# A change to a kernel

A Trainium2 kernel in Tile for eight cores. Each change is traced through the code before it is run; then its result is given, and at the end why.

## The inputs

From the reference program:

~~~python
D_MODEL = 1024
BATCH = 1
SEQ = 2048
DEPTH = 2
CHUNK = 64
HEAD_DIM = 64
ROPE_THETA = 10000.0
EPS = 1e-6
NEG_INF = -1e30
A_Q_HEADS = 8
A_KV_HEADS = 2
A_WINDOW = 128
A_WIN_CHUNKS = A_WINDOW // CHUNK
B_HEADS = 8
B_PREV_CHUNKS = 8
B_MAX_REL = 128
C_HEADS = 8
C_V_DIM = 2 * HEAD_DIM
Q_BLOCK = 128
A_Q = A_Q_HEADS * HEAD_DIM
A_KV = A_KV_HEADS * HEAD_DIM
A_W = A_Q
B_W = B_HEADS * HEAD_DIM
EVEN_IN = A_Q + 2 * A_KV + A_W + 4 * B_W
EVEN_MIX = A_W + B_W
C_QK = C_HEADS * 2 * HEAD_DIM
C_W = C_HEADS * C_V_DIM
ODD_IN = 2 * C_QK + 2 * C_W
N_EVEN = (DEPTH + 1) // 2
N_ODD = DEPTH // 2
EVEN_SIZES = (A_Q, A_KV, A_KV, A_W, B_W, B_W, B_W, B_W)
kernel_name = "chunk_causal_hybrid_swa_relbias_diffattn"
_drawn_inputs = setup_float32
def setup_float32(seed: int = 0) -> dict:
    key = jax.random.key(0)
    ks = jax.random.split(key, 24)
    f32 = jnp.float32
    def gain(k, shape):
        return jnp.ones(shape, f32) + 0.02 * jax.random.normal(k, shape, f32)
    return {
        "x": jax.random.normal(ks[0], (BATCH, SEQ, D_MODEL), f32),
        "ev_norm": gain(ks[1], (N_EVEN, D_MODEL)),
        "ev_w_in": jax.random.normal(ks[2], (N_EVEN, D_MODEL, EVEN_IN), f32) * D_MODEL ** -0.5,
        "ev_w_out": jax.random.normal(ks[3], (N_EVEN, EVEN_MIX, D_MODEL), f32) * EVEN_MIX ** -0.5,
        "ev_a_q_norm": gain(ks[4], (N_EVEN, HEAD_DIM)),
        "ev_a_k_norm": gain(ks[5], (N_EVEN, HEAD_DIM)),
        "ev_a_sinks": jax.random.normal(ks[6], (N_EVEN, A_Q_HEADS), f32),
        "ev_b_q_norm": gain(ks[7], (N_EVEN, HEAD_DIM)),
        "ev_b_k_norm": gain(ks[8], (N_EVEN, HEAD_DIM)),
        "ev_b_rel_bias": 0.5 * jax.random.normal(ks[9], (N_EVEN, B_HEADS, 2 * B_MAX_REL + 1), f32),
        "od_norm": gain(ks[10], (N_ODD, D_MODEL)),
        "od_w_in": jax.random.normal(ks[11], (N_ODD, D_MODEL, ODD_IN), f32) * D_MODEL ** -0.5,
        "od_w_out": jax.random.normal(ks[12], (N_ODD, C_W, D_MODEL), f32) * C_W ** -0.5,
        "od_q_norm": gain(ks[13], (N_ODD, HEAD_DIM)),
        "od_k_norm": gain(ks[14], (N_ODD, HEAD_DIM)),
        "od_lambda_q1": 0.1 * jax.random.normal(ks[15], (N_ODD, HEAD_DIM), f32),
        "od_lambda_k1": 0.1 * jax.random.normal(ks[16], (N_ODD, HEAD_DIM), f32),
        "od_lambda_q2": 0.1 * jax.random.normal(ks[17], (N_ODD, HEAD_DIM), f32),
        "od_lambda_k2": 0.1 * jax.random.normal(ks[18], (N_ODD, HEAD_DIM), f32),
        "od_subln": gain(ks[19], (N_ODD, C_V_DIM)),
    }
def setup_float32(seed=0):
    import zlib
    import numpy as np
    out = dict(_drawn_inputs(seed))
    spreads = {}
    factors = {'ev_norm': 8.0,
     'ev_a_q_norm': 8.0,
     'ev_a_k_norm': 8.0,
     'ev_a_sinks': 8.0,
     'ev_b_q_norm': 8.0,
     'ev_b_k_norm': 8.0,
     'ev_b_rel_bias': 2.875,
     'od_norm': 3.695,
     'od_q_norm': 7.012,
     'od_k_norm': 7.223,
     'od_lambda_q1': 2.692,
     'od_lambda_k1': 3.707,
     'od_lambda_q2': 2.876,
     'od_lambda_k2': 5.849,
     'od_subln': 8.0}
    for name, (base, spread) in spreads.items():
        noise = np.random.default_rng([zlib.crc32(name.encode()), seed]).standard_normal(out[name].shape)
        drawn = base * np.exp(spread * noise) if base else spread * noise
        out[name] = __import__('jax').numpy.asarray(drawn.astype(out[name].dtype))
    for name, factor in factors.items():
        out[name] = (out[name] * factor).astype(out[name].dtype)
    return out
def setup_inputs():
    return {k: jnp.asarray(v).astype(jnp.bfloat16) for k, v in setup_float32(0).items()}
~~~

## The kernel

This version passes the check below.

~~~python
import math
import numpy as np
import concourse.bass as bass
import concourse.tile as tile
from concourse import mybir
from concourse.masks import make_identity
F32 = mybir.dt.float32
F16 = mybir.dt.float16
BF16 = mybir.dt.bfloat16
ACT = mybir.ActivationFunctionType
ALU = mybir.AluOpType
AX = mybir.AxisListType
S, D, P, NT = 2048, 1024, 128, 16
EPS = 1e-6
BIG = 60000.0
GROUPS = [list(range(8))]
EVEN_OFF = dict(aq=0, ak=512, av=640, ag=768, bq=1280, bk=1792, bv=2304, bg=2816)
def input_shard_spec():
    eight = ("core_a", "core_b", "hbm")
    return {
        "ev_a_sinks": (None, eight),
        "ev_b_rel_bias": (None, eight, None),
    }
def _tables():
    inv = 1.0 / (10000.0 ** (np.arange(0, 64, 2, dtype=np.float32) / np.float32(64)))
    ang = np.arange(S, dtype=np.float32)[:, None] * inv[None, :].astype(np.float32)
    cos, sin = np.cos(ang).astype(np.float32), np.sin(ang).astype(np.float32)
    tok = lambda a: np.ascontiguousarray(a.reshape(NT, P, 32).transpose(1, 0, 2))
    ch = np.arange(S) // 64
    oh16 = (ch[None, :] % 16 == np.arange(16)[:, None]).astype(np.float32)
    oh32 = (ch[None, :] == np.arange(32)[:, None]).astype(np.float32)
    qa = np.zeros((16, S), np.float32)
    qb = np.zeros((32, S), np.float32)
    for t in range(NT):
        for cq in (2 * t, 2 * t + 1):
            cols = slice(cq * 64, cq * 64 + 64)
            okA = {(cq - j) % 16 for j in range(3)}
            okB = {(cq - j) % 16 for j in range(9)}
            for j in range(16):
                qa[j, cols] = 0.0 if j in okA else -BIG
                qb[j, cols] = 0.0 if j in okB else -BIG
            for c in range(2 * t - 8, 2 * t - 2):
                qb[16 + c % 16, cols] = 1.0
    qc = np.where(np.arange(32)[:, None] <= ch[None, :], 0.0, -BIG).astype(np.float32)
    auxA = np.stack([qa, oh16 * BIG], 1)
    auxB = np.stack([qb, np.concatenate([oh16 * BIG, oh16], 0)], 1)
    auxC = np.zeros((64, 2, S), np.float32)
    auxC[0, 1] = 1.0
    auxC[1:33] = np.stack([qc, oh32 * BIG], 1)
    return tok(cos), tok(sin), auxA.astype(np.float16), auxB.astype(np.float16), auxC.astype(np.float16)
def kernel(tc, ins, outs):
    nc = tc.nc
    out = outs[0]
    cos_np, sin_np, auxA_np, auxB_np, auxC_np = _tables()
    cos_d = nc.inline_tensor(cos_np, name="cos_tab")
    sin_d = nc.inline_tensor(sin_np, name="sin_tab")
    auxA_d = nc.inline_tensor(auxA_np, name="aux_a")
    auxB_d = nc.inline_tensor(auxB_np, name="aux_b")
    auxC_d = nc.inline_tensor(auxC_np, name="aux_c")
    lam_init = 0.8 - 0.6 * math.exp(-0.3)
    V, A, G, PE = nc.vector, nc.scalar, nc.gpsimd, nc.tensor
    pid = nc.partition_id()
    from contextlib import ExitStack
    with ExitStack() as es:
        es.enter_context(nc.allow_non_contiguous_dma(reason="small gathers"))
        es.enter_context(nc.allow_low_precision(reason="fp16 operands"))
        cst = es.enter_context(tc.tile_pool(name="cst", bufs=1))
        wk = es.enter_context(tc.tile_pool(name="wk", bufs=3))
        sm = es.enter_context(tc.tile_pool(name="sm", bufs=6))
        l1s = ExitStack()
        l1p = l1s.enter_context(tc.tile_pool(name="l1p", bufs=1))
        es.enter_context(tc.manual_schedule(engines={mybir.EngineType.PE, mybir.EngineType.Activation, mybir.EngineType.DVE, mybir.EngineType.Pool}))
        xo = cst.tile([P, 2, D], BF16, name="xo")
        nc.sync.dma_start(out=xo[:, 0, :], in_=ins["x"][0, bass.ds(pid * 128, 128), :])
        g1 = cst.tile([P, D], BF16, name="g1", tag="gd")
        A.dma_start(out=g1[:], in_=ins["ev_norm"][0].partition_broadcast(P))
        nc.sync.dma_start(out=xo[:, 1, :], in_=ins["x"][0, bass.ds(pid * 128 + 1024, 128), :])
        mhalf = cst.tile([P, 4], F32, name="mhalf")
        V.memset(mhalf[:], -0.5)
        warm = cst.tile([P, 1], F32, name="warm")
        A.activation(warm[:], mhalf[:, 0:1], ACT.Exp)
        QKa = l1p.tile([P, 2, S], F16, name="QKa")
        QKb = l1p.tile([P, 2, S], F16, name="QKb")
        V.memset(QKa[64:128], 0.0)
        V.memset(QKb[0:64], 0.0)
        rt2 = []
        def bload(ap1d, n, name):
            t = cst.tile([P, n], BF16, name=name)
            nc.sync.dma_start(out=t[:], in_=ap1d.partition_broadcast(P))
            return t
        gaq = bload(ins["ev_a_q_norm"][0], 64, "gaq")
        gak = bload(ins["ev_a_k_norm"][0], 64, "gak")
        gbq = bload(ins["ev_b_q_norm"][0], 64, "gbq")
        gbk = bload(ins["ev_b_k_norm"][0], 64, "gbk")
        gq2 = bload(ins["od_q_norm"][0], 64, "gq2")
        gk2 = bload(ins["od_k_norm"][0], 64, "gk2")
        cosT = cst.tile([P, NT, 32], F32, name="cosT", tag="yr0")
        sinT = cst.tile([P, NT, 32], F32, name="sinT", tag="yr1")
        nc.sync.dma_start(out=cosT[:], in_=cos_d[:])
        nc.sync.dma_start(out=sinT[:], in_=sin_d[:])
        w1 = cst.tile([P, 8, 512], BF16, name="w1")
        w1v = ins["ev_w_in"][0].rearrange("(k p) n -> p k n", p=P)
        kvh = (pid // 4) * 64
        hq = pid * 64
        secs = [("aq", hq), ("bq", hq), ("ak", kvh), ("bk", hq), ("av", kvh), ("bv", hq), ("ag", hq), ("bg", hq)]
        for j, (nm, off) in enumerate(secs):
            nc.sync.dma_start(out=w1[:, :, j * 64:(j + 1) * 64], in_=w1v[:, :, bass.ds(off + EVEN_OFF[nm], 64)])
        idb = cst.tile([P, P], BF16, name="idb")
        make_identity(nc, idb[:])
        idh = cst.tile([P, P], F16, name="idh")
        V.tensor_copy(idh[:], idb[:])
        QK2 = cst.tile([P, 2, 2, S], F16, name="QK2")
        hT = [cst.tile([P, 1024], F16, name=f"hT{h}") for h in range(2)]
        yT = [cst.tile([P, 8, 128], F16, name=f"yT{h}") for h in range(2)]
        x2 = cst.tile([P, 2, D], F32, name="x2")
        def rms_scale(dst, ssq, inv_n, eps, n):
            t = sm.tile([P, n], F32, name="rms_t", tag=f"rms{n}")
            V.tensor_scalar(t[:], ssq, inv_n, eps, ALU.mult, ALU.add)
            G.tensor_tensor(dst, t[:], mhalf[:, 0:n], ALU.pow)
        def a2a(src, dst):
            with tc.collective(replica_groups=GROUPS, shared_outs=[dst[:]], sems=1) as cc:
                (recv,) = cc.sems
                inc = cc.remote_dma_broadcast_einops(dst[:], src[:], remote_sem=recv, rearrange="R p S c -> S p R c")
                cc.wait_inc(recv, inc, acquire=[dst[:]])
        def gather(src, dst):
            with tc.collective(replica_groups=GROUPS, shared_outs=[dst[:]], sems=1) as cc:
                (recv,) = cc.sems
                inc = cc.remote_dma_broadcast_einops(dst[:], src[:], remote_sem=recv, repeat="R p f -> S p R f")
                cc.wait_inc(recv, inc, acquire=[dst[:]])
        pst = ExitStack()
        ps_ = pst.enter_context(tc.tile_pool(name="ps1", bufs=1, space=bass.MemoryType.PSUM))
        class PS:
            def tile(self, shape, dt, name=None, tag=None):
                tag = tag or name
                return ps_.tile(shape, dt, name=name, tag=tag, bufs={"pj": 2, "S": 2}.get(tag, 1))
        ps = PS()
        hn = {}
        nsq = {}
        def power(h, n):
            if n == 0:
                nsq[h] = (wk.tile([P, D], F16, name="h16", bufs=1), sm.tile([P, 2], F32, name="ss4"))
            h16, ss = nsq[h]
            c = slice(n * 512, (n + 1) * 512)
            A.activation(h16[:, c], x2[:, h, c], ACT.Square, accum_out=ss[:, n:n + 1])
        def norm_a(h):
            h16, ss = nsq[h]
            st_ = sm.tile([P, 1], F32, name="ss2")
            V.tensor_tensor(st_[:], ss[:, 0:1], ss[:, 1:2], ALU.add)
            rs = sm.tile([P, 1], F32, name="rs2")
            rms_scale(rs[:], st_[:], 1.0 / D, EPS, 1)
            hn[h] = (h16, rs)
        def norm_b(src, gain, h):
            h16, rs = hn[h]
            for n in range(2):
                c = slice(n * 512, (n + 1) * 512)
                V.scalar_tensor_tensor(h16[:, c], src[:, c], rs[:], gain[:, c], ALU.mult, ALU.mult)
            hn[h] = h16
        def spread(h, dst, tag="pt", copy=A.copy):
            h16 = hn[h]
            th = ps.tile([P, 8, P], F16, name="thp", tag=tag)
            for k in range(8):
                PE.transpose(th[:, k, :], h16[:, k * P:(k + 1) * P], idh[:])
            for n in range(2):
                copy(hT[h][:, n * 512:(n + 1) * 512], th[:, 4 * n:4 * n + 4].rearrange("p k c -> p (k c)"))
            gather(hT[h], dst)
        hA1 = [cst.tile([P, 8, 1024], F16, name=f"hB{h}", tag=f"xh{h}") for h in range(2)]
        rs0 = []
        for h in range(2):
            ss = sm.tile([P, 1], F32, name="ss2")
            A.activation(hT[h][:], xo[:, h, :], ACT.Square, accum_out=ss[:])
            rs0.append(sm.tile([P, 1], F32, name="rs2"))
            rms_scale(rs0[h][:], ss[:], 1.0 / D, EPS, 1)
        for h in range(2):
            h16 = wk.tile([P, D], F16, name="h16", bufs=1)
            th = ps.tile([P, 8, P], F16, name="thp", tag=("pt", "x")[h])
            for n in range(2):
                c = slice(n * 512, (n + 1) * 512)
                V.scalar_tensor_tensor(h16[:, c], xo[:, h, c], rs0[h][:], g1[:, c], ALU.mult, ALU.mult)
                for k in range(4 * n, 4 * n + 4):
                    PE.transpose(th[:, k, :], h16[:, k * P:(k + 1) * P], idh[:])
                A.copy(hT[h][:, c], th[:, 4 * n:4 * n + 4].rearrange("p k c -> p (k c)"))
            gather(hT[h], hA1[h])
            if h == 0:
                V.memset(QKa[64:65, 0, 0:1], 0.0)
                V.memset(QKb[0:1, 0, 0:1], 0.0)
        nc.sync.dma_start(out=QKa[64:80], in_=auxA_d[:])
        nc.sync.dma_start(out=QKb[0:32], in_=auxB_d[:])
        rel = ins["ev_b_rel_bias"]
        T = nc.dram_tensor("rel_ext", [1, 384], BF16)
        r1 = rel[0, 0:1, :]
        nc.sync.dma_start(out=T[0:1, 0:256], in_=r1[:, 1:257])
        nc.sync.dma_start(out=T[0, 256:383].unsqueeze(1), in_=r1[0, 256:257].partition_broadcast(127))
        biasn = l1p.tile([P, 256], BF16, name="biasn")
        hk = l1p.tile([P, 256], BF16, name="hk")
        cfb = cst.tile([P, 1], BF16, name="cfb")
        V.memset(cfb[:], 1.0)
        nc.sync.dma_start(out=cfb[16:32], in_=r1[0, 256:257].partition_broadcast(16))
        sinkb = cst.tile([P, 1], BF16, name="sinkb")
        nc.sync.dma_start(out=sinkb[:], in_=ins["ev_a_sinks"][0].partition_broadcast(P))
        nc.sync.dma_start(out=hk[:], in_=bass.AP(T[:].tensor, 0, [[1, P], [1, 256]]))
        def rope_tables(gq, gk, nm, pool):
            g = cst.tile([P, 2, 64], F32, name="gt" + nm)
            gn = cst.tile([P, 2, 64], F32, name="gn" + nm)
            V.tensor_scalar(g[:, 0, :], gq[:], 0.125, None, ALU.mult)
            V.tensor_copy(g[:, 1, :], gk[:])
            V.tensor_scalar(gn[:, :, 0:32], g[:, :, 32:64], -1.0, None, ALU.mult)
            V.tensor_copy(gn[:, :, 32:64], g[:, :, 0:32])
            c = pool.tile([P, NT, 2, 64], F32, name="C" + nm)
            s = pool.tile([P, NT, 2, 64], F32, name="Sn" + nm)
            def piece(j, n):
                tab, gg, dst = ((cosT, g, c), (sinT, gn, s))[n]
                V.tensor_tensor(
                    dst[:, :, j, :].rearrange("p t (h d) -> p t h d", h=2),
                    tab[:].unsqueeze(2).to_broadcast([P, NT, 2, 32]),
                    gg[:, j, :].rearrange("p (h d) -> p h d", h=2).unsqueeze(1).to_broadcast([P, NT, 2, 32]),
                    ALU.mult)
            return c, s, [lambda j=j, n=n: piece(j, n) for j in range(2) for n in range(2)]
        C1, S1, pieces = rope_tables(gaq, gak, "1", l1p)
        rt2.extend(rope_tables(gq2, gk2, "2", cst))
        for f in pieces + rt2[2]:
            f()
        gb = cst.tile([P, 2, 64], F32, name="gb")
        V.tensor_scalar(gb[:, 0, :], gbq[:], 0.125, None, ALU.mult)
        V.tensor_copy(gb[:, 1, :], gbk[:])
        sink = cst.tile([P, 1], F32, name="sink")
        nsk = cst.tile([P, 2], F32, name="nsk")
        def biases():
            V.tensor_scalar(QKb[0:32, 0, :], QKb[0:32, 0, :], cfb[0:32], None, ALU.mult)
            V.tensor_copy(biasn[:], hk[:, ::-1])
            V.tensor_copy(sink[:], sinkb[:])
            V.memset(nsk[:], 3.0e38)
            V.tensor_scalar(nsk[:, 0:1], sinkb[:], -1.0, None, ALU.mult)
        w2 = cst.tile([P, 8, 512], BF16, name="w2")
        wo1 = cst.tile([P, 8, D], BF16, name="wo1", tag="wo")
        g2 = cst.tile([P, D], BF16, name="g2", tag="gd")
        sub = cst.tile([P, 1], BF16, name="sub")
        subs = cst.tile([P, 1], F32, name="subs")
        nlam = cst.tile([P, 1], F32, name="nlam")
        lqs = [cst.tile([P, 64], BF16, name="l" + n) for n in ("q1", "k1", "q2", "k2")]
        def late_loads():
            for t, n in zip(lqs, ("q1", "k1", "q2", "k2")):
                nc.sync.dma_start(out=t[:], in_=ins["od_lambda_" + n][0].partition_broadcast(P))
            nc.sync.dma_start(out=sub[:], in_=ins["od_subln"][0].rearrange("(p o) -> p o", o=1))
            V.memset(wo1[:, 0, 0:1], 0.0)
            for h in range(2):
                nc.sync.dma_start(out=wo1[h * 64:h * 64 + 64],
                                  in_=ins["ev_w_out"][0, h * 512:h * 512 + 512, :].rearrange("(r p) n -> p r n", p=64))
            nc.sync.dma_start(out=g2[:], in_=ins["od_norm"][0].partition_broadcast(P))
            w2v = ins["od_w_in"][0].rearrange("(k p) n -> p k n", p=P)
            for j in range(4):
                nc.sync.dma_start(out=w2[:, :, j * 128:(j + 1) * 128], in_=w2v[:, :, bass.ds(pid * 128 + j * 1024, 128)])
            for m in range(2):
                nc.sync.dma_start(out=QK2[64 - 64 * m:128 - 64 * m, m], in_=auxC_d[:])
        lsum = cst.tile([P, 2], F32, name="lsum")
        lexp = cst.tile([P, 2], F32, name="lexp")
        ltmp = cst.tile([P, 2, 64], F32, name="ltmp")
        def lambdas(n):
            if n == 0:
                G.tensor_scalar(subs[:], sub[:], 0.5 * (1.0 - lam_init), None, ALU.mult)
                for j in range(2):
                    G.tensor_tensor(ltmp[:, j], lqs[2 * j][:], lqs[2 * j + 1][:], ALU.mult)
            elif n == 1:
                for j in range(2):
                    A.activation(ltmp[:, j], ltmp[:, j], ACT.Copy, accum_out=lsum[:, j:j + 1])
                A.activation(lexp[:], lsum[:], ACT.Exp)
            else:
                G.tensor_tensor(nlam[:], lexp[:, 1:2], lexp[:, 0:1], ALU.subtract)
                G.tensor_scalar(nlam[:], nlam[:], -lam_init, None, ALU.add)
        yr = []
        V1 = l1p.tile([P, NT, 128], F16, name="V1")
        V2 = cst.tile([P, NT, 130], F16, name="V2")
        V.memset(V2[:, :, 128:130], 1.0)
        SG = cst.tile([P, NT, 128], F16, name="SG")
        hA = [cst.tile([P, 8, 1024], F16, name=f"hA{h}", tag=f"xh{h}") for h in range(2)]
        def qk_norm(pj, eps):
            sq = wk.tile([P, 256], F32, name="sq", bufs=2)
            A.activation(sq[:], pj[:, 0:256], ACT.Square)
            ss = sm.tile([P, 4], F32, name="ss")
            V.tensor_reduce(ss[:], sq[:].rearrange("p (g d) -> p g d", g=4), AX.X, ALU.add)
            rs = sm.tile([P, 4], F32, name="rs")
            rms_scale(rs[:], ss[:], 1.0 / 64, eps, 4)
            qn = wk.tile([P, 4, 64], F32, name="qn", bufs=2)
            V.tensor_tensor(qn[:], pj[:, 0:256].rearrange("p (g d) -> p g d", g=4),
                            rs[:].unsqueeze(2).to_broadcast([P, 4, 64]), ALU.mult)
            return qn
        def put_qk(ps, qk16, dlo, dhi, t):
            tq = ps.tile([P, 2, P], F16, name="tq", tag="x")
            for j in range(2):
                PE.transpose(tq[:, j, :], qk16[:, j * 128:(j + 1) * 128], idh[:])
            c = slice(t * P, (t + 1) * P)
            V.tensor_copy(dlo[0:64, :, c], tq[0:64])
            A.copy(dhi[64:128, :, c], tq[64:128])
        st = {}
        dr = {}
        def live(t):
            return 0 <= t < NT
        def project1(t, ks):
            if not live(t):
                return
            if ks[0] == 0:
                st[t] = dict(pj=ps.tile([P, 512], F32, name="pj"))
            pj = st[t]["pj"]
            for k in ks:
                PE.matmul(pj[:], hA1[t // 8][:, t % 8, k * P:(k + 1) * P], w1[:, k, :], start=(k == 0), stop=(k == 7))
        def squares1(t):
            if not live(t):
                return
            d = st[t]
            d["sq"] = wk.tile([P, 256], F32, name="sq", bufs=2)
            A.activation(d["sq"][:], d["pj"][:, 0:256], ACT.Square)
        def gates1(t):
            if not live(t):
                return
            d = st[t]
            A.activation(V1[:, t, :], d["pj"][:, 256:384], ACT.Copy, scale=0.5)
            d["th"] = wk.tile([P, 128], F32, name="th", bufs=2)
            A.activation(d["th"][:], d["pj"][:, 384:512], ACT.Tanh, scale=0.5)
            ss = sm.tile([P, 4], F32, name="ss")
            V.tensor_reduce(ss[:], d["sq"][:].rearrange("p (g d) -> p g d", g=4), AX.X, ALU.add)
            d["rs"] = sm.tile([P, 4], F32, name="rs")
            rms_scale(d["rs"][:], ss[:], 1.0 / 64, EPS, 4)
        def swish1(t):
            if not live(t):
                return
            d = st[t]
            d["sg"] = wk.tile([P, 128], F32, name="sg", bufs=6)
            V.scalar_tensor_tensor(d["sg"][:], d["th"][:], 1.0, d["pj"][:, 384:512], ALU.add, ALU.mult)
        def rotate1(t):
            if not live(t):
                return
            d = st[t]
            qn = wk.tile([P, 4, 64], F32, name="qn", bufs=2)
            V.tensor_tensor(qn[:], d["pj"][:, 0:256].rearrange("p (g d) -> p g d", g=4),
                            d["rs"][:].unsqueeze(2).to_broadcast([P, 4, 64]), ALU.mult)
            qk16 = wk.tile([P, 2, 2, 64], F16, name="qk16")
            q4 = qn[:].rearrange("p (a b) d -> p a b d", a=2)
            G.tensor_tensor(qk16[:, :, 1, :], q4[:, :, 1, :], gb[:], ALU.mult)
            t1 = wk.tile([P, 2, 64], F32, name="t1", bufs=2)
            t2 = wk.tile([P, 2, 64], F32, name="t2", bufs=2)
            G.tensor_tensor(t1[:], q4[:, :, 0, :], C1[:, t], ALU.mult)
            for h in range(2):
                G.tensor_tensor(t2[:, :, h * 32:h * 32 + 32], q4[:, :, 0, 32 - h * 32:64 - h * 32],
                                S1[:, t, :, h * 32:h * 32 + 32], ALU.mult)
            G.tensor_tensor(qk16[:, :, 0, :], t1[:], t2[:], ALU.add)
            d["qk"] = qk16
        def turn1(t):
            if live(t):
                put_qk(ps, st[t]["qk"][:].rearrange("p a b d -> p (a b d)"), QKa, QKb, t)
        def geom1(t):
            n0 = max(0, t - 1)
            nn = (t + 1 - n0) * P
            f0 = max(0, t - 4)
            nf = max(0, (t - 1 - f0)) * P
            return n0, nn, f0, nf, 256 - nn, 512 - nn, 512 + nf
        def score1(t):
            if not live(t):
                return
            n0, nn, f0, nf, a0, b0, b1 = geom1(t)
            Sx = ps.tile([P, 1024], F32, name="Sx", tag="S")
            q = slice(t * P, (t + 1) * P)
            PE.matmul(Sx[:, a0:256], QKa[:, 0, q], QKa[:, 1, n0 * P:(t + 1) * P], start=True, stop=True)
            PE.matmul(Sx[:, b0:512], QKb[:, 0, q], QKb[:, 1, n0 * P:(t + 1) * P], start=True, stop=False)
            PE.matmul(Sx[:, b0:512], idb[:], biasn[:, 256 - nn:256], start=False, stop=True)
            if nf:
                PE.matmul(Sx[:, 512:b1], QKb[:, 0, q], QKb[:, 1, f0 * P:f0 * P + nf], start=True, stop=True)
            st[t]["S"] = Sx
        def peaks1(t):
            if not live(t):
                return
            n0, nn, f0, nf, a0, b0, b1 = geom1(t)
            Sx = st[t]["S"]
            nm = sm.tile([P, 2], F32, name="nm")
            V.tensor_reduce(nm[:, 0:1], Sx[:, a0:256], AX.X, ALU.max, negate=True)
            V.tensor_reduce(nm[:, 1:2], Sx[:, b0:b1], AX.X, ALU.max, negate=True)
            V.tensor_tensor(nm[:], nm[:], nsk[:], ALU.min)
            st[t]["nm"] = nm
        def exps1(t):
            if not live(t):
                return
            n0, nn, f0, nf, a0, b0, b1 = geom1(t)
            d = st[t]
            Sx, nm = d["S"], d["nm"]
            d["p"] = p = wk.tile([P, 1024], F16, name="p1", bufs=2)
            d["l"] = l = sm.tile([P, 2], F32, name="l")
            d["es"] = es = sm.tile([P, 1], F32, name="es")
            A.activation(p[:, a0:256], Sx[:, a0:256], ACT.Exp, bias=nm[:, 0:1], accum_out=l[:, 0:1])
            A.activation(p[:, b0:b1], Sx[:, b0:b1], ACT.Exp, bias=nm[:, 1:2], accum_out=l[:, 1:2])
            A.activation(es[:], sink[:], ACT.Exp, bias=nm[:, 0:1])
        def sums1(t):
            if not live(t):
                return
            d = st[t]
            V.tensor_tensor(d["l"][:, 0:1], d["l"][:, 0:1], d["es"][:], ALU.add)
            d["r"] = sm.tile([P, 2], F32, name="r")
            V.reciprocal(d["r"][:], d["l"][:])
        def flip1(t, tag="pt"):
            if not live(t):
                return
            n0, nn, f0, nf, a0, b0, b1 = geom1(t)
            d = st[t]
            cols = [a0 + i * P for i in range(nn // P)] + [b0 + i * P for i in range(nn // P)] + [512 + i * P for i in range(nf // P)]
            d["pt"] = ps.tile([P, 8, P], F16, name="pt", tag=tag)
            for i, c in enumerate(cols):
                PE.transpose(d["pt"][:, i, :], d["p"][:, c:c + P], idh[:])
        def land1(t):
            if not live(t) or "pts" in st[t]:
                return
            n0, nn, f0, nf, a0, b0, b1 = geom1(t)
            n = 2 * (nn // P) + nf // P
            d = st[t]
            d["pts"] = wk.tile([P, 8, P], F16, name="pts", bufs=2)
            A.copy(d["pts"][:, 0:n, :], d["pt"][:, 0:n, :])
        def mix1(t, tag="x"):
            if not live(t):
                return
            n0, nn, f0, nf, a0, b0, b1 = geom1(t)
            d = st[t]
            kts = [n0 + i for i in range(nn // P)] * 2 + [f0 + i for i in range(nf // P)]
            na, n = nn // P, len(kts)
            o = ps.tile([P, 128], F32, name="o", tag=tag)
            for i in range(n):
                lo = 0 if i < na else 64
                PE.matmul(o[:, lo:lo + 64], d["pts"][:, i, :], V1[:, kts[i], lo:lo + 64],
                          start=(i == 0 or i == na), stop=(i == na - 1 or i == n - 1))
            d["y"] = y = wk.tile([P, 128], F16, name="y1")
            for j in range(2):
                c = slice(j * 64, j * 64 + 64)
                V.scalar_tensor_tensor(y[:, c], o[:, c], d["r"][:, j:j + 1], d["sg"][:, c], ALU.mult, ALU.mult)
        def tail1(t):
            if not live(t):
                return
            y = st.pop(t)["y"]
            ty = ps.tile([P, P], F16, name="ty", tag="x")
            PE.transpose(ty[:], y[:], idh[:])
            dr[t] = ty
        def drop1(t):
            if live(t):
                (A.copy if t < 11 else V.tensor_copy)(yT[t // 8][:, t % 8, :], dr.pop(t)[:])
        pos = {}
        def out1(h, n, tag):
            pos[h, n] = po = ps.tile([P, 512], F32, name="po", tag=tag)
            c = slice(n * 512, (n + 1) * 512)
            for k in range(8):
                PE.matmul(po[:], yr[h][:, k, :], wo1[:, k, c], start=(k == 0), stop=(k == 7))
        def add1(h, n):
            c = slice(n * 512, (n + 1) * 512)
            V.tensor_tensor(x2[:, h, c], pos.pop((h, n))[:], xo[:, h, c], ALU.add)
        EARLY = 2
        def project2(t, ks):
            if not live(t):
                return
            if ks[0] == 0:
                if t < EARLY:
                    st[t] = dict(pj=ps.tile([P, 1024], F32, name="Sx", tag="S"))
                else:
                    st[t] = dict(pj=ps.tile([P, 512], F32, name="pj", tag=("pj", "pj", "pt")[(t - EARLY) % 3] if t < 8 else "S"))
            pj = st[t]["pj"]
            for k in ks:
                PE.matmul(pj[:, 0:512], hA[t // 8][:, t % 8, k * P:(k + 1) * P], w2[:, k, :], start=(k == 0), stop=(k == 7))
        def gates2(t):
            if not live(t):
                return
            d = st[t]
            sq = wk.tile([P, 256], F32, name="sq", bufs=2)
            A.activation(sq[:], d["pj"][:, 0:256], ACT.Square)
            A.copy(V2[:, t, 0:128], d["pj"][:, 256:384])
            th = wk.tile([P, 128], F32, name="th", bufs=2)
            A.activation(th[:], d["pj"][:, 384:512], ACT.Tanh, scale=0.5)
            ss = sm.tile([P, 4], F32, name="ss")
            V.tensor_reduce(ss[:], sq[:].rearrange("p (g d) -> p g d", g=4), AX.X, ALU.add)
            d["rs"] = sm.tile([P, 4], F32, name="rs")
            rms_scale(d["rs"][:], ss[:], 1.0 / 64, EPS, 4)
            V.scalar_tensor_tensor(SG[:, t, :], th[:], 1.0, d["pj"][:, 384:512], ALU.add, ALU.mult)
        def rotate2(t):
            if t not in st or "qk" in st[t]:
                return
            C2, S2, _ = rt2
            d = st[t]
            qn = wk.tile([P, 4, 64], F32, name="qn", bufs=2)
            V.tensor_tensor(qn[:], d["pj"][:, 0:256].rearrange("p (g d) -> p g d", g=4),
                            d["rs"][:].unsqueeze(2).to_broadcast([P, 4, 64]), ALU.mult)
            q4 = qn[:].rearrange("p (a b) d -> p a b d", a=2)
            t1 = wk.tile([P, 2, 2, 64], F16, name="u1", bufs=3)
            t2 = wk.tile([P, 2, 2, 64], F16, name="u2", bufs=3)
            bc = lambda a, n: a.unsqueeze(2).to_broadcast([P, 2, 2, n])
            for hh, E in ((0, G), (1, V)):
                E.tensor_tensor(t2[:, :, :, hh * 32:hh * 32 + 32], q4[:, :, :, 32 - hh * 32:64 - hh * 32],
                                bc(S2[:, t, :, hh * 32:hh * 32 + 32], 32), ALU.mult)
            V.tensor_tensor(t1[:], q4, bc(C2[:, t], 64), ALU.mult)
            d["qk"] = (t1, t2)
        def turn2(t):
            if t not in st or "qk" not in st[t]:
                return
            qk16 = st.pop(t)["qk"]
            turned.add(t)
            tq = ps.tile([P, 2, P], F32, name="tq", tag="x" if t < 5 else "pj")
            for j in range(2):
                for n in range(2):
                    PE.matmul(tq[:, j, :], qk16[n][:, j].rearrange("p b d -> p (b d)"), idh[:], start=(n == 0), stop=(n == 1))
            c = slice(t * P, (t + 1) * P)
            for m in range(2):
                A.copy(QK2[m * 64:m * 64 + 64, m, :, c], tq[m * 64:m * 64 + 64])
        def regain(h, n, tag):
            out1(h, n, tag)
            add1(h, n)
        def step1(s):
            drop1(s - 6)
            land1(s - 5)
            gates1(s - 1)
            project1(s, (0, 1, 2))
            if s == 13:
                yr.extend(cst.tile([P, 8, 128], F16, name=f"yr{h}", tag=f"yr{h}") for h in range(2))
                a2a(yT[0], yr[0])
            sums1(s - 5)
            turn1(s - 2)
            swish1(s - 1)
            exps1(s - 4)
            project1(s, (3, 4))
            score1(s - 3)
            rotate1(s - 1)
            mix1(s - 5)
            peaks1(s - 3)
            if s == 14:
                for n in range(2):
                    regain(0, n, ("S", "x")[n])
                    power(0, n)
                norm_a(0)
            if s == 15:
                norm_b(x2[:, 0, :], g2, 0)
            project1(s, (5, 6, 7))
            squares1(s)
            flip1(s - 4)
            tail1(s - 5)
            if s == 1:
                biases()
                late_loads()
            if 4 <= s <= 6:
                lambdas(s - 4)
        def flush1(s):
            if s == NT:
                drop1(s - 6)
            if s > NT + 1:
                land1(s - 5)
            exps1(s - 4)
            if s == NT:
                gates1(s - 1)
                turn1(s - 2)
                score1(s - 3)
                land1(s - 5)
                peaks1(s - 3)
                swish1(s - 1)
                sums1(s - 5)
                spread(0, hA[0], "x", V.tensor_copy)
                rotate1(s - 1)
                flip1(s - 4)
                mix1(s - 5, "pj")
                score1(s - 2)
                peaks1(s - 2)
                return
            if s == NT + 1:
                land1(s - 5)
            if s == NT + 2:
                turn1(s - 3)
                score1(s - 3)
                peaks1(s - 3)
            flip1(s - 4, ("pt", "pj")[s % 2])
            sums1(s - 5)
            tail1(s - 6)
            drop1(s - 6)
            mix1(s - 5, "pj")
        turned = set()
        def step2(s_, between=None):
            project2(s_, (0, 1, 2, 3, 4, 5, 6))
            turn2(s_ - (3 if s_ < 8 else 2))
            project2(s_, (7,))
            gates2(s_)
            if s_ < 8:
                rotate2(s_ - 1)
            if between:
                between()
            if s_ >= 8:
                rotate2(s_)
        for s_ in range(NT):
            step1(s_)
        for s_ in range(NT, NT + 4):
            flush1(s_)
        land1(NT - 1)
        tail1(NT - 2)
        sums1(NT - 1)
        drop1(NT - 2)
        mix1(NT - 1, "pj")
        project2(0, (0, 1))
        tail1(NT - 1)
        drop1(NT - 1)
        a2a(yT[1], yr[1])
        project2(0, (2, 3, 4, 5, 6, 7))
        gates2(0)
        project2(1, tuple(range(8)))
        gates2(1)
        for s_ in range(EARLY):
            rotate2(s_)
        pst.close()
        l1s.close()
        ps2_ = es.enter_context(tc.tile_pool(name="ps2", bufs=1, space=bass.MemoryType.PSUM, reuse_waits="tile"))
        class PS2:
            def tile(self, shape, dt, name=None, tag=None):
                tag = tag or name
                return ps2_.tile(shape, dt, name=name, tag=tag, bufs={"S": 4, "pj": 2}.get(tag, 1))
        ps = PS2()
        for s_ in range(EARLY, 3):
            step2(s_)
        for n in range(2):
            regain(1, n, "S")
            power(1, n)
        norm_a(1)
        wo2 = cst.tile([P, 8, D], BF16, name="wo2", tag="wo")
        nc.sync.dma_start(out=wo2[:], in_=ins["od_w_out"][0].rearrange("(r p) n -> p r n", p=P))
        l2p = es.enter_context(tc.tile_pool(name="l2p", bufs=1, reuse_waits="tile"))
        wc = es.enter_context(tc.tile_pool(name="wc", bufs=2, reuse_waits="tile"))
        yT2 = [l2p.tile([P, 8, 128], F16, name=f"zT{h}") for h in range(2)]
        yr2 = [l2p.tile([P, 8, 128], F16, name=f"zr{h}") for h in range(2)]
        fin = [l2p.tile([P, D], BF16, name=f"fin{h}") for h in range(2)]
        s2 = {}
        def unit_list(i):
            return [(i, k0, min(i + 1, k0 + 4)) for k0 in range(0, i + 1, 4)]
        def score2(i, k0):
            d = s2.setdefault(i, {})
            k1 = min(i + 1, k0 + 4)
            w, wo = (k1 - k0) * P, (min(k1, i) - k0) * P
            n = i // 4 + 1
            q = slice(i * P, (i + 1) * P)
            if k0 == 0:
                d["nm16"] = sm.tile([P, 2], F16, name="nm16")
                if n > 1:
                    d["nm"] = sm.tile([P, 2, 4], F32, name="nm2")
            Sx = [ps.tile([P, 512], F32, name="Sa", tag="S") for m in range(2)]
            if wo:
                for m in range(2):
                    r = slice(m * 64, m * 64 + 64)
                    PE.matmul(Sx[m][:, 0:wo], QK2[r, m, 0, q], QK2[r, m, 1, k0 * P:k0 * P + wo], start=True, stop=True)
            if w > wo:
                for m in range(2):
                    PE.matmul(Sx[m][:, wo:w], QK2[:, m, 0, q], QK2[:, m, 1, q], start=True, stop=True)
            for m in range(2):
                dst = d["nm"][:, m, k0 // 4:k0 // 4 + 1] if n > 1 else d["nm16"][:, m:m + 1]
                V.tensor_reduce(dst, Sx[m][:, 0:w], AX.X, ALU.max, negate=True)
            if k1 == i + 1 and n > 1:
                V.tensor_reduce(d["nm16"][:], d["nm"][:, :, 0:n], AX.X, ALU.min)
        def seat2(i):
            d = s2[i]
            row = ps.tile([P, 2, P], F32, name="row", tag="S")
            for m in range(2):
                PE.matmul(row[0:1, m, :], d["nm16"][:, m:m + 1], idh[:], start=True, stop=True)
            for m in range(2):
                r = 64 - 64 * m
                A.copy(QK2[r:r + 1, m, 0, i * P:(i + 1) * P], row[0:1, m])
            d["seated"] = True
        def flip2(u, m):
            i, k0, k1 = u
            q = slice(i * P, (i + 1) * P)
            St = ps.tile([P, 4, P], F32, name="St", tag="pj")
            for k in range(k0, k1):
                PE.matmul(St[:, k - k0, :], QK2[:, m, 1, k * P:(k + 1) * P], QK2[:, m, 0, q], start=True, stop=True)
            pm = wc.tile([P, 4, P], F16, name="pm", bufs=6)
            A.activation(pm[:, 0:k1 - k0], St[:, 0:k1 - k0], ACT.Exp)
            return pm
        def mix2(u, m, pm):
            i, k0, k1 = u
            d = s2[i]
            if "o" not in d:
                d["o"] = ps.tile([P, 260], F32, name="o", tag=("x", "pt")[rank[i] % 2])
            for k in range(k0, k1):
                PE.matmul(d["o"][:, m * 130:m * 130 + 129], pm[:, k - k0, :], V2[:, k, 0:129],
                          start=(k == 0 and m == 0), stop=(k == i and m == 1))
        def blend2(i):
            d = s2[i]
            o = d["o"]
            w = sm.tile([P, 4], F32, name="w2s")
            A.activation(w[:, 0:1], o[:, 128:129], ACT.Copy, scale=nlam[:])
            A.copy(w[:, 1:2], o[:, 258:259])
            A.activation(w[:, 2:3], o[:, 128:129], ACT.Copy, scale=math.sqrt(EPS))
            t2 = wc.tile([P, 128], F32, name="t2b", bufs=2)
            A.activation(t2[:], o[:, 130:258], ACT.Copy, scale=w[:, 0:1])
            A.activation(w[:, 3:4], w[:, 2:3], ACT.Square, scale=w[:, 1:2])
            d["w"], d["t2"] = w, t2
        def join2(i):
            d = s2[i]
            d["oc"] = oc = wc.tile([P, 128], F32, name="oc", bufs=3)
            V.scalar_tensor_tensor(oc[:], d["o"][:, 0:128], d["w"][:, 1:2], d["t2"][:], ALU.mult, ALU.add)
            d["ep"] = d["w"][:, 3:4]
        def scale2(i):
            d = s2[i]
            jk = wc.tile([P, 128], F32, name="jk", bufs=1)
            ss = sm.tile([P, 1], F32, name="sso")
            A.activation(jk[:], d["oc"][:], ACT.Square, accum_out=ss[:])
            d["og"] = og = wc.tile([P, 128], F32, name="og", bufs=2)
            E = V if i == order[-1] else G
            E.tensor_tensor(og[:], d["oc"][:], SG[:, i, :], ALU.mult)
            t = sm.tile([P, 1], F32, name="rst")
            E.tensor_scalar(t[:], ss[:], 1.0 / 128, d["ep"], ALU.mult, ALU.add)
            rs = sm.tile([P, 1], F32, name="rso")
            G.tensor_tensor(rs[:], t[:], mhalf[:, 0:1], ALU.pow)
            d["f"] = rs
        def shape2(i):
            d = s2[i]
            d["y"] = y = wc.tile([P, 128], F16, name="y2", bufs=6)
            (V if i == order[-1] else G).tensor_scalar(y[:], d["og"][:], d["f"][:], None, ALU.mult)
        def keep_warm(n):
            junk = ps.tile([P, 512], F32, name="junk", tag="S")
            for _ in range(n):
                PE.matmul(junk[:], idh[:], QK2[:, 0, 1, 0:512], start=True, stop=True)
        def tail2(grp):
            if grp == clans[-1]:
                keep_warm(10)
            ty = ps.tile([P, 4, P], F16, name="ty2", tag="pj")
            for n, i in enumerate(grp):
                PE.transpose(ty[:, n, :], s2.pop(i)["y"][:], idh[:])
            s2["ty", grp] = ty
        def drop2(grp):
            i = grp[0]
            A.activation(yT2[i // 8][:, i % 8:i % 8 + len(grp), :], s2.pop(("ty", grp))[:, 0:len(grp)], ACT.Copy, scale=subs[:])
        fa = [cst.tile([P, 2, 8, 512], BF16, name=f"fa{h}", tag=f"xh{h}") for h in range(2)]
        po2 = {}
        def out2(h, n, ks):
            c = slice(n * 512, (n + 1) * 512)
            if ks[0] == 0:
                po2[h, n] = ps.tile([P, 512], F32, name="po2", tag="S")
            po = po2[h, n]
            for k in ks:
                PE.matmul(po[:], yr2[h][:, k, :], wo2[:, k, c], start=(k == 0), stop=(k == 7))
            if ks[-1] == 7:
                V.tensor_tensor(fin[h][:, c], po[:], x2[:, h, c], ALU.add)
        def deliver(h, n):
            c = slice(n * 512, (n + 1) * 512)
            gather(fin[h][:, c], fa[h][:, n])
            store(h, n)
        def store(h, n):
            c = slice(n * 512, (n + 1) * 512)
            ov = out[0, h * 1024:(h + 1) * 1024, c].rearrange("(r p) d -> p r d", p=P)
            nc.sync.dma_start(out=ov, in_=fa[h][:, n])
        order = list(range(NT))
        rank = {i: n for n, i in enumerate(order)}
        clans = [(0, 1, 2, 3), (4, 5, 6, 7), (8, 9, 10, 11), (12, 13, 14), (15,)]
        units = [u for i in order for u in unit_list(i)]
        NU = len(units)
        AHEAD = 6
        plan = {}
        def at_tick(j, kind, f, *a):
            plan.setdefault((j, kind), []).append((f, a))
        def fire(j, kind):
            for f, a in plan.pop((j, kind), []):
                f(*a)
        LO, HI = (0, 1, 2, 3), (4, 5, 6, 7)
        def arrive(j, grp):
            drop2(grp)
            if 7 in grp:
                a2a(yT2[0], yr2[0])
                for n in range(2):
                    at_tick(j + 4 + 3 * n, "pe", out2, 0, n, LO)
                    at_tick(j + 5 + 3 * n, "pe", out2, 0, n, HI)
                    at_tick(j + 6 + 3 * n, "pe", deliver, 0, n)
            if grp == clans[-1]:
                a2a(yT2[1], yr2[1])
                keep_warm(9)
                with tc.collective(replica_groups=GROUPS, shared_outs=[fa[1][:]], sems=2) as cc:
                    incs = []
                    for n in range(2):
                        out2(1, n, LO + HI)
                        incs.append(cc.remote_dma_broadcast_einops(fa[1][:, n], fin[1][:, n * 512:(n + 1) * 512],
                                                                   remote_sem=cc.sems[n], repeat="R p f -> S p R f"))
                    for n in range(2):
                        cc.wait_inc(cc.sems[n], incs[n], acquire=[fa[1][:, n]])
                for n in range(2):
                    store(1, n)
        todo, wait = [], []
        for n, (i, k0, k1) in enumerate(units):
            todo.append((score2, i, k0))
            todo.extend((seat2, t) for t in wait)
            wait = [i] if k1 == i + 1 else []
        todo.extend((seat2, t) for t in wait)
        asked = 0
        def ask(n):
            nonlocal asked
            while todo:
                f, *a = todo[0]
                if n == 0 or (f is score2 and a[0] not in turned):
                    return
                if f is score2:
                    n -= 1
                    asked += 1
                todo.pop(0)
                f(*a)
        step2(3, lambda: ask(1))
        norm_b(x2[:, 1, :], g2, 1)
        step2(4, lambda: ask(1))
        spread(1, hA[1], "S")
        for s_ in range(5, 8):
            step2(s_, lambda: ask(1))
        START = 3
        j, held, t, nxt = 0, None, 0, 8
        while j < NU or held or plan:
            now, u = [], None
            fire(t, "join")
            if j < NU and s2.get(units[j][0], {}).get("seated"):
                u = units[j]
                j += 1
            for m in range(2):
                if u:
                    now.append(flip2(u, m))
                if held:
                    mix2(held[0], m, held[1][m])
            fire(t, "pe")
            fire(t, "act")
            if START <= t and nxt < NT:
                step2(nxt, lambda: ask(1))
                nxt += 1
            else:
                if t < 3:
                    rotate2(7)
                    turn2(5 + t)
                if nxt in (NT, NT + 1):
                    turn2(nxt - 2)
                    nxt += 1
                ask(2 if asked - j < 8 else 1)
            fire(t, "dve")
            if held and held[0][2] == held[0][0] + 1:
                i = held[0][0]
                at_tick(t + 1, "join", blend2, i)
                at_tick(t + 1, "join", join2, i)
                at_tick(t + 2, "act", scale2, i)
                at_tick(t + 2, "dve", shape2, i)
                for grp in clans:
                    if i == max(grp, key=lambda t: rank[t]):
                        at_tick(t + 4, "pe", tail2, grp)
                        at_tick(t + 4, "act", arrive, t + 4, grp)
            held = (u, now) if u else None
            t += 1
~~~

## The check

Each version is built for the chip and then run in the instruction-level simulator with its race detector on. The run must end, and the outputs must be finite and agree with the reference within bounds. A version can fail by a data race, a semaphore race, a deadlock, NaN or inf, wrong values, a read of memory that it has not written, or a refusal by the build. The simulator fills memory that was never written with NaN and refuses most reads of bytes that still belong to an earlier tile. Tile gives a tile its slot at its first write; tiles of one tag take their slots in the order in which the code first writes them, while other ready work may be reordered; a deadlock over slots is found when the kernel is built.

## Change 1, to the kernel above

~~~diff
--- before.py
+++ after.py
@@ -4,6 +4,7 @@
 import concourse.tile as tile
 from concourse import mybir
 from concourse.masks import make_identity
+from concourse.libnrt import PhysicalAddress, get_dma_mask_from_physical, logical_to_physical_core_id
 F32 = mybir.dt.float32
 F16 = mybir.dt.float16
 BF16 = mybir.dt.bfloat16
@@ -763,13 +764,19 @@
                 a2a(yT2[1], yr2[1])
                 keep_warm(9)
                 with tc.collective(replica_groups=GROUPS, shared_outs=[fa[1][:]], sems=2) as cc:
-                    incs = []
                     for n in range(2):
                         out2(1, n, LO + HI)
-                        incs.append(cc.remote_dma_broadcast_einops(fa[1][:, n], fin[1][:, n * 512:(n + 1) * 512],
-                                                                   remote_sem=cc.sems[n], repeat="R p f -> S p R f"))
-                    for n in range(2):
-                        cc.wait_inc(cc.sems[n], incs[n], acquire=[fa[1][:, n]])
+                    for arm in tc.SwitchCoreId([mybir.EngineType.Pool]):
+                        first, me = arm.logical - arm.logical % 8, arm.logical % 8
+                        chip = [logical_to_physical_core_id(first + r, arm.node_id_4, trn_type="TRN2") for r in range(8)]
+                        masks = [get_dma_mask_from_physical(c, chip[0]) for c in chip]
+                        root = PhysicalAddress.from_phys(chip[0], node_id=arm.node_id_4)
+                        for n in range(2):
+                            cc.remote_dma(fa[1][:, n, me], fin[1][:, n * 512:(n + 1) * 512], remote_sem=cc.sems[n],
+                                          pid=root.pnc, routing_id=root.rid, dma_engine_mask=masks[me])
+                        if me == 0:
+                            for n in range(2):
+                                cc.wait_inc(cc.sems[n], sum(bin(m).count("1") for m in masks), acquire=[fa[1][:, n]])
                 for n in range(2):
                     store(1, n)
         todo, wait = [], []
~~~

### Trace

1. Hunk by hunk.
   - Hunk 1 adds an import of three address helpers. It touches no buffer.
   - Hunk 2, in `arrive` for `clans[-1]`, drops `incs`, the two `remote_dma_broadcast_einops` calls and the waits that every core ran. It adds a `tc.SwitchCoreId` on Pool with one arm per core, two `cc.remote_dma` calls per arm into `fa[1][:, n, me]` at `pid=root.pnc`, and two `wait_inc` calls only where `me == 0`. The two `out2` calls and the unconditional `store(1, n)` loop stay. The buffers are `fin[1]`, `fa[1]` (tag `xh1`) and `cc.sems[0..1]`; the PSUM tag is `S`.

2. Are the new names bound before use? `PhysicalAddress`, `get_dma_mask_from_physical` and `logical_to_physical_core_id` come from hunk 1. `arm.logical` and `arm.node_id_4` come from the switch object. For logical core 5, `first` = 0, `me` = 5, and `chip` holds 8 entries. `masks` is computed for the eight senders toward `chip[0]`, and `masks[5]` is the one used. Signatures inside the helpers are not printed, so nothing is settled about them beyond the names agreeing.

3. Do the shapes agree? `fa[1]` is `[P, 2, 8, 512]` BF16, so `fa[1][:, n, me]` is `[128, 512]`. The source `fin[1][:, n*512:(n+1)*512]` is `[128, 512]` BF16. Both move 1024 bytes per partition, with no cast. Sender r lands in slot r, which is the slot that `repeat="R p f -> S p R f"` gave it and the one that `store` reads as `p r d`. The layout on the root is right.

4. Is the source ready? `out2(1, 0, LO + HI)` has `ks[0] == 0`, so it opens a `po2` bank of tag `S`. It runs eight matmuls with `start=(k == 0)` and `stop=(k == 7)`, and VectorE then writes `fin[1][:, 0:512]` with `x2[:, 1, 0:512]` added. `out2(1, 1, ...)` does the same for columns 512 to 1023. Both precede the switch, and the sends read those tiles by name, so Tile has the read-after-write edges. Only the order in the code changes here: the first send no longer stands before the second `out2`.

5. Can the root's count be met? Core 0 waits on `cc.sems[n]` for `sum(bin(m).count("1") for m in masks)`. Each of the eight senders makes one DMA per n on `masks[me]`. If each engine in a mask adds one, the total is exactly that sum. The Trainium skill's DMA page says participating engines each post an increment after their data, and that only the full count means everything has landed. Waiting for the whole sum therefore does not accept one sender's increments for another's. There are two semaphores, one per half, so halves do not mix. How a mask maps to increments in `remote_dma` is not printed.

6. What of cores 1 to 7 and their semaphores? The broadcast gave each core eight contributions. Now `pid=root.pnc` and `routing_id=root.rid` are the same in the arms of all eight cores, since `root` is built from `chip[0]`. On core 3 nothing increments `cc.sems[n]`, and nothing there waits on it because `me == 0` is false. No deadlock follows from the removed wait; it left together with the increments that served it.

7. What writes `fa[1]` on core 3? The candidates are listed.
   - `deliver` is called only through `at_tick(..., deliver, 0, n)`, so it fills `fa[0]`.
   - The collective in `arrive` is the only producer of `fa[1]`. Arm 3 issues `cc.remote_dma(fa[1][:, n, 3], ...)`, whose destination is on core 0, not core 3.
   - No memset or local copy of `fa[1]` appears.

   On cores 1 to 7 the local `fa[1]` therefore receives zero bytes of its 16384 per partition.

8. Who reads it there? After the switch comes `for n in range(2): store(1, n)`, outside any `me` condition. It does `nc.sync.dma_start(out=ov, in_=fa[h][:, n])` with `h = 1`. On core 3, `store(1, 0)` reads `fa[1][:, 0]`, 128 partitions by 8 by 512, and `store(1, 1)` reads the rest.

9. Which bytes does that DMA meet? `fa` uses `tag=f"xh{h}"` in pool `cst` with `bufs=1`. The slot `xh1` first held `hA1[1]`, `[P, 8, 1024]` F16, 16 KiB per partition. It then held `hA[1]`, of the same size, filled by `spread(1, hA[1], "S")` and read by `project2` for t = 8 to 15. `fa[1]` is 2·8·512·2 = 16384 bytes, the same slot exactly. On core 3 those bytes are still the transposed normalised activations written under `hA[1]`. The check refuses a read of bytes that still belong to an earlier tile, and this read covers all of them.

10. Could the builder have stopped this? It traces all arms, and `shared_outs=[fa[1][:]]` names the tile, so the slot is assigned. The missing write shows only when a non-root core runs. Could the check look only at core 0's output? The printed lines do not say. Even then, the load from `fa[1]` still executes on cores 1 to 7, and the refusal concerns the read, not the comparison. If the read were allowed, rows 1024 to 2047 on those cores would be F16 activations reinterpreted as BF16, which is wrong or non-finite.

11. Is there a race as well? On core 0, `acquire=[fa[1][:, n]]` orders the remote writes before `store`. On the others no remote write to local `fa[1]` exists to collide with. The readiness exchange before the sends belongs to `tc.collective`, whose lines are not shown.

12. Weighing. On the root, the data, slots and counts agree. On cores 1 to 7, `store(1, 0)` reads a tile that nothing on that core wrote, over bytes last written as `hA[1]`, on every schedule. Wrong values would come only after that read. A pass would need both the stale read to go unnoticed and the other cores' outputs to be ignored. The forecast is a refused read of another tile's data at the last stores of a non-root core.

Verdict before the run: it reads memory that it has not written, or goes out of bounds (chance of passing: 20 in 100).

### Result

The version read memory that it had not written, or went out of bounds.

~~~text
concourse.bass_interp.WorkerFailure: Worker process crashed during simulation: 2 (exit code 1), 3 (exit code 1), 5 (exit code 1), 6 (exit code 1), 8 (exit code 1)
Worker 2 raised RuntimeError: Attempt to read data for sbuf tensor fa1_1734 (id: 385) accessed memory that's potentially conflicting with
- hA1_281 (line 275, id: 71)
(The other workers' errors are in this exception's `raised`, and on stderr.)
~~~

## Trying a fix

Steps 7 to 9 already found this: worker 2's conflict between fa1_1734 and hA1_281 is the read of `fa[1]` by the unconditional `store(1, n)` while slot `xh1` still holds `hA[1]`. The repair confines those stores to the arm whose core receives the sends, on that switch's engine.

~~~diff
--- before.py
+++ after.py
@@ -736,8 +736,8 @@
             gather(fin[h][:, c], fa[h][:, n])
             store(h, n)
-        def store(h, n):
+        def store(h, n, E=nc.sync):
             c = slice(n * 512, (n + 1) * 512)
             ov = out[0, h * 1024:(h + 1) * 1024, c].rearrange("(r p) d -> p r d", p=P)
-            nc.sync.dma_start(out=ov, in_=fa[h][:, n])
+            E.dma_start(out=ov, in_=fa[h][:, n])
         order = list(range(NT))
         rank = {i: n for n, i in enumerate(order)}
@@ -778,6 +778,5 @@
                             for n in range(2):
                                 cc.wait_inc(cc.sems[n], sum(bin(m).count("1") for m in masks), acquire=[fa[1][:, n]])
-                for n in range(2):
-                    store(1, n)
+                                store(1, n, G)
         todo, wait = [], []
         for n, (i, k0, k1) in enumerate(units):
~~~

Only core 0 now reads `fa[1]`, and inside its arm each store waits for that arm's announced count, so the stale read is gone. The stores move to Pool, the engine that the switch covers. The main risk is that rows 1024 to 2047 stay unwritten on cores 1 to 7: if their outputs are compared, values fail. The mask count is a second risk, since no printed result has confirmed it. Chance of passing: 54 in 100.

The patched version passed the check.

The run confirms that the patch cures the fault: the reads of `fa[1]` sit in the arm that receives the data, and the mask sum is met. It was not run on a chip. It also shows that the check does not need rows 1024 to 2047 from the other cores, which now leave them unwritten. Given up is the issue of the last two stores from `nc.sync`: they and their waits now stand in Pool's queue.

## Why change 1 failed

A count promises data only on the core it is sent to. A dependent after the join waits for the largest total over the arms, and the join pads the other arms up to it, so the non-root store was released with no data landed. Before the change, `remote_dma_broadcast_einops` pushed to all cores. On a chip, the non-root cores would send old activations to their `out`.

The trace in hindsight. Steps 7 to 9 decided the case and hold.

Step 6 is false in "nothing there waits on it because `me == 0` is false": the store after the join waits for the root's total, and the join pads core 3 up to it. That padding, not an absent wait, prevents a hang. Step 1 is false in "the waits that every core ran": `wait_inc` only declares a count by default.

Step 5 left the mapping from mask to increments open; the patched version keeps the same sum and ends. Step 10's doubts are settled: the read itself is refused, and the patched version passes although the other cores no longer store those rows. Step 11 rested on unshown lines of `tc.collective`.

To carry over. When a broadcast to all cores becomes a send to one root, check that every later read of the receiving buffer is also confined to the root, or that something else writes the bytes it reads on the other cores, since a count padded at the join releases a reader on the other cores without any data.
